# A change to a kernel

A Trainium2 kernel in Tile. Each change is traced through the code before it is run; then its result is given, and at the end why.

## The inputs

From the reference program:

~~~python
D_MODEL = 2048
BATCH = 1
SEQ = 256
DEPTH = 1
HEAD_DIM = 128
N_MIX_HEADS = D_MODEL // HEAD_DIM
A_HEADS = N_MIX_HEADS // 4
B_HEADS = (N_MIX_HEADS - A_HEADS) // 2
C_HEADS = N_MIX_HEADS - A_HEADS - B_HEADS
A_DK = HEAD_DIM
A_DV = HEAD_DIM
A_W = A_HEADS * A_DK
B_W = B_HEADS * HEAD_DIM
C_W = C_HEADS * HEAD_DIM
MIX_W = A_W + B_W + C_W
IN_SPLITS = [A_W, A_W, A_W, A_W, B_W, B_W, B_W, B_HEADS, C_W, C_W, C_W]
IN_COLS = sum(IN_SPLITS)
A_CHUNK = 64
B_Q_BLOCK = 128
C_BLOCK = 256
C_TOPK = 3
C_Q_BLOCK = 64
D_FF = 5632
CONV_W = 3
PLE_DIM = 256
EPS = 1e-6
TINY = 1e-30
NEG = -1e30
MIX_WIDTH = D_MODEL
ATTN_HEAD_DIM = 64
ATTN_WIDTH = MIX_WIDTH // 2
ATTN_HEADS = ATTN_WIDTH // ATTN_HEAD_DIM
DILATION_PATTERNS = ((128, 1), (512, 4), (2048, 16))
QBLK = 128
GLA_WIDTH = MIX_WIDTH - ATTN_WIDTH
GLA_HEADS = 4
GLA_KEY_WIDTH = GLA_WIDTH // 2
GLA_HEAD_DK = GLA_KEY_WIDTH // GLA_HEADS
GLA_HEAD_DV = GLA_WIDTH // GLA_HEADS
GLA_GATE_RANK = 16
GLA_GATE_TAU = 16.0
def setup_inputs(seed=0):
    out = dict(first_inputs(seed))
    for name, value in second_inputs(seed + 1).items():
        if name != "x":
            out[name + "_2"] = value
    return out
def setup_inputs(seed=0):
    import zlib
    import numpy as np
    out = dict(_drawn_inputs(seed))
    spreads = {}
    factors = {'attn_norm': 3.324,
     'fox_bf': 3.708,
     'hgrn_onorm': 7.82,
     'fox_qnorm': 8.0,
     'fox_knorm': 8.0,
     'moba_qnorm': 8.0,
     'moba_knorm': 8.0,
     'ffn_norm': 3.572,
     'conv_b': 8.0,
     'ple_norm': 200.0,
     'attn_norm_w_2': 4.369,
     'rel_bias_table_2': 13.458,
     'gla_gate_b_fwd_2': 6.519,
     'gla_gate_b_bwd_2': 6.834,
     'gla_norm_w_2': 22.958,
     'ffn_norm_w_2': 15.415,
     'final_norm_w_2': 22.344}
    for name, (base, spread) in spreads.items():
        noise = np.random.default_rng([zlib.crc32(name.encode()), seed]).standard_normal(out[name].shape)
        drawn = base * np.exp(spread * noise) if base else spread * noise
        out[name] = __import__('jax').numpy.asarray(drawn.astype(out[name].dtype))
    for name, factor in factors.items():
        out[name] = (out[name] * factor).astype(out[name].dtype)
    return out
~~~

## The kernel

This version passes the check below. Parts that the changes do not touch are left out, as marked.

~~~python
import math
from contextlib import ExitStack
from itertools import count
import numpy as np
import concourse.bass as bass
import concourse.tile as tile
from concourse import mybir
from concourse._compat import with_exitstack
F32 = mybir.dt.float32
F32R = mybir.dt.float32r
AF = mybir.ActivationFunctionType
ALU = mybir.AluOpType
AX = mybir.AxisListType
P = 128
T = 256
D = 2048
KT = D // P
NCH = D // 512
FF = 5632
KG = 2
EPS = 1e-6
TINY = 1e-30
NEG = -1e30
W_IN_SIZES = dict(aq=512, af=512, ai=512, ag=512, bq=768, bk=768, bv=768, bf=6, cq=768, ck=768, cv=768)
W_IN_ORDER = ["af", "aq", "ai", "ag", "bf", "bq", "bk", "bv", "cq", "ck", "cv"]
W_IN_WIDTHS = [512, 512, 512, 512, 262, 512, 512, 512, 512, 512, 512, 512, 512, 256]
# ... lines 27 to 29 left out
W_D = [512] * 4
W_FF = [512] * 11
class Weight:
    def __init__(self, ap, kt, widths):
        self.ap, self.kt, self.widths = ap, kt, widths
        self.base = [0]
        for n in widths:
            self.base.append(self.base[-1] + kt * P * n)
    def block(self, c, g):
        n = self.widths[c]
        sz = P * KG * n
        o = self.base[c] + g * sz
        return self.ap[o : o + sz].rearrange("(p f) -> p f", p=P)
@with_exitstack
def two_blocks_kernel(ctx: ExitStack, tc: tile.TileContext, A: dict, out: bass.AP):
    nc = tc.nc
    sb = ctx.enter_context(tc.tile_pool(name="sb", bufs=1))
    ps = ctx.enter_context(tc.tile_pool(name="ps", bufs=4, space=bass.MemoryType.PSUM))
    dr = ctx.enter_context(tc.tile_pool(name="dr", bufs=1, space=bass.MemoryType.DRAM))
    uid = count()
    def new(shape, tag, bufs, dt=F32):
        return sb.tile(shape, dt, tag=tag, bufs=bufs, name=f"{tag}_{next(uid)}")
    def t4k(dt=F32):
        return new([P, 1024], "t4k", 4, dt)
    def t2k():
        return new([P, 512], "t2k", 8)
    def t1k():
        return new([P, T], "t1k", 6)
    def col(n):
        return new([P, n], f"col{n}", 8)
    def chunk_tile(dt=F32):
        return new([P, 2, 512], "pj", 8, dt)
    def psum(tag="tp"):
        return ps.tile([P, 512], F32, tag=tag, bufs=4, name=f"{tag}_{next(uid)}")
    act, dve, pe, pool = nc.scalar.activation, nc.vector, nc.tensor, nc.gpsimd
    W = {
        "in": Weight(A["w_in"], 16, W_IN_WIDTHS),
        "out": Weight(A["w_out"], 16, W_D),
        "gate": Weight(A["w_gate"], 16, W_FF),
        "up": Weight(A["w_up"], 16, W_FF),
        "down": Weight(A["w_down"], 44, W_D),
        "pgate": Weight(A["w_ple_gate"], 16, W_D),
        "pproj": Weight(A["w_ple_proj"], 2, W_D),
        "in2": Weight(A["w_in_2"], 16, W_IN2_WIDTHS),
        "out2": Weight(A["w_out_2"], 16, W_D),
        "gate2": Weight(A["w_gate_2"], 16, W_FF),
        "up2": Weight(A["w_up_2"], 16, W_FF),
        "down2": Weight(A["w_down_2"], 44, W_D),
    }
    loads, ahead = count(), [False]
    def load_weight(w, c, g):
        deep = ahead[0] and next(loads) % 7 > 2
        raw = new([P, KG * 512], "t4k", 4) if deep else new([P, KG * 512], "raw", 3)
        nc.sync.dma_start(raw[:, : KG * w.widths[c]], w.block(c, g))
        return raw
    ident = new([P, P], "ident", 1)
# ... lines 86 to 98 left out
    CONV = [cols[:, 64 + 44 * i : 108 + 44 * i] for i in range(3)]
    CONVB = cols[:, 196:240]
    FQN, FKN, MQN, MKN = (cols[:, 240 + i : 241 + i] for i in range(4))
    mhalf = new([P, 16], "mhalf", 1)
    dve.memset(mhalf, -0.5)
    def split_weight(w, c, g, tiles=None):
        n = KG * w.widths[c]
        raw = early.pop(0) if early else load_weight(w, c, g)
        hi, lo = tiles or (new([P, KG * 512], "whi", 5, F32R), new([P, KG * 512], "wlo", 5, F32R))
        with tc.high_priority():
            act(hi[:, :n], raw[:, :n], AF.Copy)
            dve.tensor_tensor(lo[:, :n], raw[:, :n], hi[:, :n].bitcast(F32), op=ALU.subtract)
        return hi, lo
    side, tick = [], [0]
    def add_side(gen, after=0):
        side.append([tick[0] + after, gen])
    def pump(width=2):
        tick[0] += 1
        for entry in [e for e in side if e[0] <= tick[0]][:width]:
            wait = next(entry[1], None)
            if wait is None:
                side.remove(entry)
            else:
                entry[0] = tick[0] + wait
    def three_products(o, xhi, xlo, m, wh, wl, first, last):
        tok = slice(m * P, (m + 1) * P)
        pe.matmul(o, xhi[:, tok], wh, start=first, stop=False)
        pe.matmul(o, xhi[:, tok], wl, start=False, stop=False)
        pe.matmul(o, xlo[:, tok], wh, start=False, stop=last)
    def product(w, c, xs, k0=0, order=None, width=2):
        n = w.widths[c]
        acc = [psum("acc"), psum("acc")]
        groups = order if order is not None else list(range(len(xs) // KG))
        for gi, g in enumerate(groups):
            while any(x is None for x in xs[g * KG : g * KG + KG]):
                pump()
            hi, lo = split_weight(w, c, k0 // KG + g)
            for j in range(KG):
                xhi, xlo = xs[g * KG + j]
                first = gi == 0 and j == 0
                last = gi == len(groups) - 1 and j == KG - 1
                wh, wl = hi[:, j * n : (j + 1) * n], lo[:, j * n : (j + 1) * n]
                for m in range(2):
                    three_products(acc[m][:, :n], xhi, xlo, m, wh, wl, first, last)
            pump(width)
        return acc
    def stationary(src, tag, scale=None):
        hi = new([P, T], tag, 32, F32R)
        lo = new([P, T], tag, 32, F32R)
        if scale is None:
            act(hi, src, AF.Copy)
            dve.tensor_tensor(lo, src, hi.bitcast(F32), op=ALU.subtract)
        else:
            act(hi, src, AF.Copy, scale=scale)
            dve.scalar_tensor_tensor(lo, src, scale, hi.bitcast(F32), ALU.mult, ALU.subtract)
        return hi, lo
    def transpose_pair(views, dst=None):
        t = psum() if dst is None else dst
        for m, v in enumerate(views):
            pe.transpose(t[:, m * P : (m + 1) * P], v, ident)
        return t[:, :T]
    def norm_chunk(c, g, st):
        rows = [h[c][:, m] for m in range(2)]
        if st.rho is not None:
            rows = [t2k(), t2k()]
            for m in range(2):
                act(rows[m], h[c][:, m], AF.Copy, scale=st.rho[:, m : m + 1])
        for kk in range(4):
            if kk == 2:
                yield 1
            k = c * 4 + kk
            t = transpose_pair([rows[m][:, kk * P : (kk + 1) * P] for m in range(2)])
            st.xs[k] = stationary(t, "xT", g[:, k : k + 1])
        for m in range(2):
            junk = t2k()
            act(junk, h[c][:, m], AF.Square, accum_out=st.ssq[:, m, c : c + 1])
        if c == NCH - 1:
            token_r(st)
    class NormState:
        def __init__(self, rho=None):
            self.rho = rho
            self.ssq = new([P, 2, NCH], "ssq", 2)
            self.xs = [None] * KT
            self.r = new([P, 2], "r2", 2)
    def rsqrt_mean(ss, n, count_):
        ms = new([P, 16], "ms", 4)
        r = new([P, 16], "rs", 8)
        dve.tensor_scalar(ms[:, :n], ss, 1.0 / count_, EPS, ALU.mult, ALU.add)
        pool.tensor_tensor(r[:, :n], ms[:, :n], mhalf[:, :n], op=ALU.pow)
        return r[:, :n]
    def token_r(st):
        ss = new([P, 2], "ss2", 2)
        dve.tensor_reduce(ss, st.ssq, AX.X, ALU.add)
        ms = new([P, 2], "ms2", 2)
        dve.tensor_scalar(ms, ss, 1.0 / D, EPS, ALU.mult, ALU.add)
        pool.tensor_tensor(st.r, ms, mhalf[:, :2], op=ALU.pow)
        if st.rho is not None:
            inv = new([P, 2], "rinv", 2)
            dve.reciprocal(inv, st.rho)
            dve.tensor_tensor(st.r, st.r, inv, op=ALU.mult)
    def evacuate(acc, r, n=512, func=AF.Copy, dst=None):
        t = chunk_tile() if dst is None else dst
        for m in range(2):
            act(t[:, m, :n], acc[m][:, :n], func, scale=r[:, m : m + 1])
        return t
    def load_const(name, n, tag):
        t = new([P, n], tag, 1, A[name].dtype)
        nc.sync.dma_start(t[:, : A[name].shape[1]], A[name])
        return t
    def load_matrix(name, n, tag):
        src = A[name]
        t = new([P, n], tag, 1, F32R)
        w = src.shape[1]
        for o in range(0, w, 1024):
            e = min(o + 1024, w)
            raw = new([P, KG * 512], "raw", 3)
            nc.sync.dma_start(raw[:, : e - o], src[:, o:e])
            dve.tensor_copy(t[:, o:e], raw[:, : e - o])
        return t
    def load_row(ap, n, tag, bufs):
        t = new([P, n], tag, bufs)
        nc.sync.dma_start(t[:, : ap.shape[0]], ap.partition_broadcast(P))
        return t
# ... lines 222 to 224 left out
    xs, r = st.xs, st.r
# ... lines 226 to 233 left out
    dve.tensor_tensor(sm, sm, sm, op=ALU.subtract)
    lb, oml = t2k(), t2k()
    new([P, 16], "pad0", 1)
    def lower_bounds():
        t = psum()
        for j in range(4):
            pe.matmul(t[:, j * P : (j + 1) * P], sm[:, j : j + 1].broadcast_to([P, P]), ident, start=True, stop=True)
        act(lb, t, AF.Copy)
        act(oml, t, AF.Copy, scale=-1.0, bias=1.0)
        yield 1
    mix = [None] * KT
# ... lines 245 to 249 left out
    add_side(lower_bounds(), 5)
    acc = product(w, 0, xs, width=1)
    new([P, 16], "pad1", 1)
    negr = new([P, 2], "negr", 1)
# ... lines 254 to 262 left out
    f, s = v3(t4k()), v3(t4k())
    hk = chunk_tile()
    for m in range(2):
        act(f[:, m], acc[m], AF.Sigmoid, scale=r[:, m : m + 1])
        act(hk[:, m], acc[m], AF.Sigmoid, scale=negr[:, m : m + 1])
    dve.tensor_tensor(hk, hk, bc2(oml), op=ALU.mult)
    dve.tensor_tensor(f, f, bc2(oml), op=ALU.mult)
# ... lines 270 to 274 left out
    dve.scalar_tensor_tensor(f, s, -50.0 * math.log(2.0) * 2.0**-50, f, ALU.mult, ALU.add)
    ghi, glo = chunk_tile(F32R), chunk_tile(F32R)
    act(ghi, f, AF.Copy)
    dve.tensor_tensor(glo, f, ghi.bitcast(F32), op=ALU.subtract)
    def hgrn_head(hh):
# ... lines 280 to 283 left out
        for m in range(2):
# ... lines 285 to 289 left out
            e = t4k().rearrange("p (l t) -> p l t", l=8)
            for half in range(2):
                d = psum()
                cs = slice(m * P + half * 512, m * P + (half + 1) * 512)
                pe.matmul(d, ghi[:, m, hs], hm[:, cs], start=True, stop=False)
                pe.matmul(d, glo[:, m, hs], hm[:, cs], start=False, stop=True)
                act(e[:, half * 4 : half * 4 + 4], d.rearrange("p (l t) -> p l t", l=4), AF.Exp)
            qh = t4k().rearrange("p (l t) -> p l t", l=8)
            qs, ks = (slice(0, 8), slice(0, 7)) if m else (slice(1, 8), slice(0, 8))
# ... lines 299 to 310 left out
            if m == 1:
                pe.matmul(ap1[:, 3 * P : 4 * P], kx, qh[:, xi], start=True, stop=True)
                ax = new([P, P], "kx", 4)
                act(ax, ap1[:, 3 * P : 4 * P], AF.Copy)
            am = t4k()
            dve.tensor_tensor(am[:, :512], ap0, hmask[:, :512], op=ALU.mult)
# ... lines 317 to 334 left out
        yield 2
        mix[hh] = stationary(transpose_pair([o_sb[:, m] for m in range(2)]), "hid")
    hq = evacuate(product(w, 1, xs), r, func=AF.Silu)
    hv = evacuate(product(w, 2, xs), r)
    for hh in range(4):
        add_side(hgrn_head(hh), 6 * hh)
    hg = evacuate(product(w, 3, xs), r, func=AF.Silu)
    for hh in range(4):
        gs = hg[:, :, hh * P : (hh + 1) * P]
        dve.tensor_tensor(gs, gs, onorm[:, None, :].broadcast_to([P, 2, P]), op=ALU.mult)
    def head_norm(t, o, n):
        nh = n // P
        v = t[:, :, o : o + n].rearrange("p m (h d) -> p m h d", d=P)
        sq = t4k()[:, : 2 * n].rearrange("p (m h d) -> p m h d", m=2, d=P)
        dve.tensor_tensor(sq, v, v, op=ALU.mult)
        ss = col(8)
        dve.tensor_reduce(ss[:, : 2 * nh].rearrange("p (m h) -> p m h", m=2), sq, AX.X, ALU.add)
        rr = rsqrt_mean(ss[:, : 2 * nh], 2 * nh, P).rearrange("p (m h) -> p m h", m=2)
        for m in range(2):
            dve.tensor_tensor(v[:, m], v[:, m], rr[:, m, :, None].broadcast_to([P, nh, P]), op=ALU.mult)
    def softmax_rows(lg, parts):
        nm, sm, rc = col(2), col(2), col(2)
        for m, (a, b) in enumerate(parts):
            dve.tensor_reduce(nm[:, m : m + 1], lg[:, a:b], AX.X, ALU.max, negate=True)
            act(lg[:, a:b], lg[:, a:b], AF.Exp, bias=nm[:, m : m + 1], accum_out=sm[:, m : m + 1])
        dve.reciprocal(rc, sm)
        for m, (a, b) in enumerate(parts):
            dve.tensor_scalar(lg[:, a:b], lg[:, a:b], rc[:, m : m + 1], None, ALU.mult)
    def causal_weights(pts, i, qv, kv, gq, gk, make_bias):
        sub, btile = make_bias()
        qT, kT = t1k(), t1k()
        act(qT, transpose_pair(qv), AF.Copy, scale=gq)
        act(kT, transpose_pair(kv), AF.Copy, scale=gk)
        yield 1
        sp = psum()
        pe.matmul(sp[:, 0:P], qT[:, 0:P], kT[:, 0:P], start=True, stop=True)
        pe.matmul(sp[:, P : 3 * P], qT[:, P:T], kT, start=True, stop=True)
        lg = t2k()
        dve.scalar_tensor_tensor(
            lg[:, :384], sp[:, :384], P**-0.5, btile[:, :384], ALU.mult, ALU.subtract if sub else ALU.add
        )
        softmax_rows(lg, ((0, P), (P, 384)))
        yield 2
        pt = psum()
        for j in range(3):
            pe.transpose(pt[:, j * P : (j + 1) * P], lg[:, j * P : (j + 1) * P], ident)
        pts[i] = t2k()
        act(pts[i][:, :384], pt[:, :384], AF.Copy)
    def causal_values(pts, i, vv, idx):
        while pts[i] is None:
            yield 1
        o = psum()
        pe.matmul(o[:, 0:P], vv[0], pts[i][:, 0:P], start=True, stop=True)
        pe.matmul(o[:, P:T], vv[0], pts[i][:, P:T], start=True, stop=False)
        pe.matmul(o[:, P:T], vv[1], pts[i][:, T : 3 * P], start=False, stop=True)
        mix[idx] = stationary(o[:, :T], "hid")
    def tiles_of(t, o):
        return [t[:, m, o : o + P] for m in range(2)]
    c4 = evacuate(product(w, 4, xs), r, 262)
    lf = new([P, 2, 6], "lf", 1)
    dve.tensor_tensor(lf, c4[:, :, 0:6], fbf[:, None, 0:6].broadcast_to([P, 2, 6]), op=ALU.add)
    fa = new([P, 2, 6], "lfa", 1)
    dve.scalar_tensor_tensor(fa, lf, -1.0, lf, ALU.mult, ALU.min)
    act(fa, fa, AF.Exp)
    act(fa, fa, AF.Ln, bias=1.0)
    dve.scalar_tensor_tensor(lf, lf, 0.0, fa, ALU.min, ALU.subtract)
    head_norm(c4, 6, 256)
    fcum = new([P, 2, 6], "fcum", 1)
    def fox_cumsum():
        yield 1
        t = psum()
        pe.matmul(t[:, 0:6], umat, lf[:, 0], start=True, stop=True)
        pe.matmul(t[:, 6:12], ones, lf[:, 0], start=True, stop=False)
        pe.matmul(t[:, 6:12], umat, lf[:, 1], start=False, stop=True)
        dve.tensor_copy(fcum, t[:, 0:12].rearrange("p (m h) -> p m h", m=2))
    add_side(fox_cumsum())
    c5 = evacuate(product(w, 5, xs), r)
    head_norm(c5, 0, 512)
    c6 = evacuate(product(w, 6, xs), r)
    head_norm(c6, 0, 512)
    def fox_bias(hh):
        fb = psum()
        lb0 = lf[:, 0, hh : hh + 1].broadcast_to([P, P])
        lb1 = lf[:, 1, hh : hh + 1].broadcast_to([P, P])
        pe.matmul(fb[:, 0:P], lb0, umat, start=True, stop=True)
        pe.matmul(fb[:, P:T], lb0, ones, start=True, stop=False)
        pe.matmul(fb[:, P:T], lb1, umat, start=False, stop=True)
        bt = t2k()
        for m, (a, b) in enumerate(((0, P), (P, 384))):
            dve.scalar_tensor_tensor(
                bt[:, a:b], fb[:, : b - a], fcum[:, m, hh : hh + 1], foxmask[:, a:b], ALU.subtract, ALU.add
            )
        return True, bt
    def fox_weights(hh):
        q = tiles_of(c4, 6 + hh * P) if hh < 2 else tiles_of(c5, (hh - 2) * P)
        k = tiles_of(c6, hh * P) if hh < 4 else tiles_of(c7, (hh - 4) * P)
        add_side(causal_weights(fw_, hh, q, k, FQN, FKN, lambda: fox_bias(hh)), 4)
    fw_ = [None] * 6
    for hh in range(4):
        fox_weights(hh)
    c7 = evacuate(product(w, 7, xs), r)
    head_norm(c7, 0, 256)
    for hh in range(2):
        add_side(causal_values(fw_, hh, tiles_of(c7, 256 + hh * P), 4 + hh), 1)
    for hh in range(4, 6):
        fox_weights(hh)
    c8 = evacuate(product(w, 8, xs), r)
    for hh in range(2, 6):
        add_side(causal_values(fw_, hh, tiles_of(c8, (hh - 2) * P), 4 + hh), 1)
    def moba_bias(hh):
        bt = new([P, 384], "mbias", 2)
        nc.sync.dma_start(bt, A["moba_bias"][hh])
        return False, bt
    def moba_weights(hh):
        q = tiles_of(c9, hh * P) if hh < 4 else tiles_of(c10, (hh - 4) * P)
        k = tiles_of(c10, 256 + hh * P) if hh < 2 else tiles_of(c11, (hh - 2) * P)
        add_side(causal_weights(mw, hh, q, k, MQN, MKN, lambda: moba_bias(hh)), 4)
    mw = [None] * 6
    c9 = evacuate(product(w, 9, xs), r)
    head_norm(c9, 0, 512)
    c10 = evacuate(product(w, 10, xs), r)
    head_norm(c10, 0, 512)
    for hh in range(2):
        moba_weights(hh)
    c11 = evacuate(product(w, 11, xs), r)
    head_norm(c11, 0, 512)
    for hh in range(2, 6):
        moba_weights(hh)
    c12 = evacuate(product(w, 12, xs), r)
    for hh in range(4):
        add_side(causal_values(mw, hh, tiles_of(c12, hh * P), 10 + hh), 1)
    c13 = evacuate(product(w, 13, xs), r, 256)
    for hh in range(4, 6):
        add_side(causal_values(mw, hh, tiles_of(c13, (hh - 4) * P), 10 + hh), 1)
    def add_to_h(c, acc):
        for m in range(2):
            dve.tensor_tensor(h[c][:, m], h[c][:, m], acc[m], op=ALU.add)
    def residual_norm(w, xin, g, rho, order=None):
        st = NormState(rho)
        for c in range(NCH):
            add_to_h(c, product(w, c, xin, order=order if c == 0 else None))
            add_side(norm_chunk(c, g, st), 1)
        return st.xs, st.r
    ahead[0] = True
    xs, r = residual_norm(W["out"], mix, G_FFN, r)
    def strassen_operands(xs):
        sx = {}
        def make():
            for gp in MIXED:
                for k in range(gp * KG, gp * KG + KG):
                    while xs[k] is None or xs[k + 8] is None:
                        yield 1
                    yield 1
                    a, b = t1k(), t1k()
                    for t, (hi, lo) in ((a, xs[k]), (b, xs[k + 8])):
                        dve.tensor_tensor(t, hi.bitcast(F32), lo.bitcast(F32), op=ALU.add)
                    a11, a21, a12, a22 = a[:, :P], a[:, P:], b[:, :P], b[:, P:]
                    fm = t2k()
                    d, s2, s3, s4 = (fm[:, i * P : (i + 1) * P] for i in range(4))
                    dve.tensor_tensor(d, a21, a22, op=ALU.subtract)
                    dve.tensor_tensor(s2, d, a11, op=ALU.subtract)
                    dve.tensor_tensor(s3, a11, a21, op=ALU.subtract)
                    dve.tensor_tensor(s4, s2, a12, op=ALU.add)
                    x = chunk_tile(F32R)
                    act(x[:, 0], fm, AF.Copy)
                    dve.tensor_tensor(x[:, 1], fm, x[:, 0].bitcast(F32), op=ALU.subtract)
                    sx[k] = x
        add_side(make(), 1)
        return sx
    MIXED = (0, 2)
    def split_raw(raw):
        hi, lo = new([P, KG * 512], "whi", 5, F32R), new([P, KG * 512], "wlo", 5, F32R)
        act(hi, raw, AF.Copy)
        dve.tensor_tensor(lo, raw, hi.bitcast(F32), op=ALU.subtract)
        return hi, lo
    def pair_product(wa, wb, u, xs, sx):
        while any(k not in sx for gp in MIXED for k in range(gp * KG, gp * KG + KG)):
            pump()
        p1, q6, q5, q7 = (psum() for _ in range(4))
        p2, q4, q3, x22 = (psum("acc") for _ in range(4))
        ca, cb = chunk_tile(), chunk_tile()
        add, sub = ALU.add, ALU.subtract
        begun = set()
        def products(bank, st, wt, stop):
            (shi, slo), (hi, lo) = st, wt
            for j in range(KG):
                wh, wl = hi[:, j * 512 : (j + 1) * 512], lo[:, j * 512 : (j + 1) * 512]
                pe.matmul(bank, shi(j), wh, start=id(bank) not in begun, stop=False)
                begun.add(id(bank))
                pe.matmul(bank, shi(j), wl, start=False, stop=False)
                pe.matmul(bank, slo(j), wh, start=False, stop=stop and j == KG - 1)
        def plain(g, m):
            tok = slice(m * P, (m + 1) * P)
            return lambda j: xs[g * KG + j][0][:, tok], lambda j: xs[g * KG + j][1][:, tok]
        def mixed(gp, i):
            fs = slice(i * P, (i + 1) * P)
            return lambda j: sx[gp * KG + j][:, 0, fs], lambda j: sx[gp * KG + j][:, 1, fs]
        half = KT // KG // 2
        for gp in range(half):
            if gp not in MIXED:
                for w_, banks in ((wa, (p2, q4)), (wb, (q3, x22))):
                    for g in (gp, gp + half):
                        wt = split_weight(w_, u, g)
                        for m in range(2):
                            products(banks[m], plain(g, m), wt, g == KT // KG - 1)
                        if gp > MIXED[-1]:
                            pump(1)
                continue
            last = gp == MIXED[-1]
            b11, b12, b21, b22 = (load_weight(w_, u, g) for g in (gp, gp + half) for w_ in (wa, wb))
            with tc.high_priority():
                f11 = split_raw(b11)
                t1 = b11
                dve.tensor_tensor(t1, b11, b12, op=ALU.add)
                f21 = split_raw(b21)
                f22 = split_raw(b22)
                t3 = b12
                dve.tensor_tensor(t3, b12, b22, op=ALU.add)
            products(p1, plain(gp, 0), f11, last)
            products(p2, plain(gp + half, 0), f21, gp == half - 1)
            products(q3, mixed(gp, 3), f22, gp == half - 1)
            with tc.high_priority():
                ft1 = split_raw(t1)
                t2 = b22
                dve.tensor_tensor(t2, t1, b22, op=ALU.add)
                ft3 = split_raw(t3)
                t4 = b21
                dve.tensor_tensor(t4, t2, b21, op=ALU.add)
            products(q5, mixed(gp, 0), ft1, last)
            products(q7, mixed(gp, 2), ft3, last)
            with tc.high_priority():
                ft2 = split_raw(t2)
            products(q6, mixed(gp, 1), ft2, last)
            with tc.high_priority():
                ft4 = split_raw(t4)
            products(q4, plain(gp + half, 1), ft4, gp == half - 1)
            if last:
                act(ca[:, 0], p1, AF.Copy)
                dve.tensor_tensor(ca[:, 1], ca[:, 0], q6, op=add)
                dve.scalar_tensor_tensor(cb[:, 0], ca[:, 1], -1.0, q5, ALU.mult, add)
                dve.tensor_tensor(ca[:, 1], ca[:, 1], q7, op=add)
                dve.tensor_tensor(cb[:, 1], cb[:, 0], q7, op=sub)
        for t, bank in ((ca[:, 0], p2), (ca[:, 1], q4), (cb[:, 0], q3), (cb[:, 1], x22)):
            dve.tensor_tensor(t, t, bank, op=add)
        return ca, cb
    def conv_unit(u, xs, r, sx):
        if sx is None:
            gt = evacuate(product(W["gate"], u, xs), r)
            ut = evacuate(product(W["up"], u, xs), r)
        else:
            gt, ut = pair_product(W["gate"], W["up"], u, xs, sx)
            for t in (gt, ut):
                for m in range(2):
                    act(t[:, m], t[:, m], AF.Copy, scale=r[:, m : m + 1])
        def hidden(kk):
            i = u * 4 + kk
            t = psum()
            fs = slice(kk * P, (kk + 1) * P)
            tg = transpose_pair([gt[:, m, fs] for m in range(2)], t)
            tu = transpose_pair([ut[:, m, fs] for m in range(2)], t[:, T:])
            cv = t1k()
            act(cv, tg, AF.Identity, scale=CONV[2][:, i : i + 1], bias=CONVB[:, i : i + 1])
            dve.scalar_tensor_tensor(cv[:, 1:], tg[:, : T - 1], CONV[1][:, i : i + 1], cv[:, 1:], ALU.mult, ALU.add)
            dve.scalar_tensor_tensor(cv[:, 2:], tg[:, : T - 2], CONV[0][:, i : i + 1], cv[:, 2:], ALU.mult, ALU.add)
            act(cv, cv, AF.Gelu_apprx_tanh)
            dve.tensor_tensor(cv, cv, tu, op=ALU.mult)
            return stationary(cv, "hid")
        return hidden
    def swiglu_unit(u, xs, r, sx):
        if sx is None:
            sg = evacuate(product(W["gate2"], u, xs), r, func=AF.Silu)
            up = product(W["up2"], u, xs)
        else:
            sg, ut = pair_product(W["gate2"], W["up2"], u, xs, sx)
            for m in range(2):
                act(sg[:, m], sg[:, m], AF.Silu, scale=r[:, m : m + 1])
            up = [ut[:, m] for m in range(2)]
        for m in range(2):
            dve.scalar_tensor_tensor(sg[:, m], up[m], r[:, m : m + 1], sg[:, m], ALU.mult, ALU.mult)
        def hidden(kk):
            return stationary(transpose_pair([sg[:, m, kk * P : (kk + 1) * P] for m in range(2)]), "hid")
        return hidden
    def fill(hid, o, hidden, wait):
        if wait:
            yield 1
        for kk in range(4):
            hid[o + kk] = hidden(kk)
            yield 1
    def ffn(unit, down, xs, r, g):
        groups = [(0,), (1, 2), (3, 4), (5, 6), (7, 8)] + ([(9, 10)] if g is not None else [(9,), (10,)])
        prev = None
        st = NormState() if g is not None else None
        sx = strassen_operands(xs)
        def drain(u0, hid, chunks, last=False):
            for c in chunks:
                add_to_h(c, product(down, c, hid, k0=u0 * 4))
                if last:
                    add_side(norm_chunk(c, g, st), 1)
        for us in groups:
            hid = [None] * (4 * len(us))
            for i, u in enumerate(us):
                add_side(fill(hid, 4 * i, unit(u, xs, r, sx if u else None), u > 0))
                if prev is not None:
                    step = NCH // len(us)
                    drain(*prev, range(i * step, (i + 1) * step))
            prev = (us[0], hid)
        if g is None:
            return final_rows(down, *prev)
        drain(*prev, range(NCH), True)
        return st.xs, st.r
    xs, r = ffn(conv_unit, W["down"], xs, r, G_PLE)
    pt = v3(t2k())
    nc.sync.dma_start(pt, A["p"].rearrange("(m p) d -> p m d", p=P))
    px = [None, None]
    def ple_input():
        for k in range(2):
            px[k] = stationary(transpose_pair([pt[:, m, k * P : (k + 1) * P] for m in range(2)]), "hid")
            yield 1
    add_side(ple_input())
    st = NormState()
    for c in range(NCH):
        acc = product(W["pgate"], c, xs)
        sg = chunk_tile()
        for m in range(2):
            act(sg[:, m], acc[m], AF.Sigmoid, scale=r[:, m : m + 1])
        acc = product(W["pproj"], c, px)
        for m in range(2):
            dve.tensor_tensor(sg[:, m], sg[:, m], acc[m], op=ALU.mult)
            dve.tensor_tensor(h[c][:, m], h[c][:, m], sg[:, m], op=ALU.add)
        add_side(norm_chunk(c, G_ATTN2, st), 1)
    xs, r = st.xs, st.r
    tbl = new([33, 16], "tbl", 1)
    dve.memset(tbl, 1.0)
    nc.sync.dma_start(tbl[0:32], A["rel_bias_table_2"])
    oh = new([33, 512], "t2k", 8)
    nc.sync.dma_start(oh, A["mod_onehot"])
    vdr = dr.tile([16, 512], F32, name="vdr")
    def mod_bias_rows():
        yield 1
        vps = psum()
        pe.matmul(vps[0:16], tbl, oh, start=True, stop=True)
        vec = new([16, 512], "t2k", 8)
        act(vec, vps[0:16], AF.Copy)
        nc.sync.dma_start(vdr, vec)
    add_side(mod_bias_rows())
    ahead[0] = False
    mix = [None] * KT
    w = W["in2"]
    gm = load_matrix("gla_m", 1152, "cm")
    gmask = load_const("gla_mask", 896, "cmask")
    gw = new([17, 2, 512], "t4k", 4)
    nc.sync.dma_start(gw, A["gla_w"])
    c0 = evacuate(product(w, 0, xs), r, 288)
    rq = new([P, 2], "rq", 1)
    dve.tensor_scalar(rq, r, P**-0.5, None, ALU.mult)
    la = [None, None]
    def gla_gate(dd):
        lrt = new([17, T], "t1k", 6)
        dve.memset(lrt, 1.0)
        yield 1
        t = psum()
        for m in range(2):
            pe.transpose(t[0:16, m * P : (m + 1) * P], c0[:, m, dd * 16 : dd * 16 + 16], ident)
        dve.tensor_copy(lrt[0:16], t[0:16, :T])
        yield 1
        z, e = v3(t4k()), v3(t4k())
        for m in range(2):
            zp = psum()
            pe.matmul(zp, lrt[:, m * P : (m + 1) * P], gw[:, dd], start=True, stop=True)
            act(z[:, m], zp, AF.Copy)
        dve.scalar_tensor_tensor(e, z, -1.0, z, ALU.mult, ALU.min)
        act(e, e, AF.Exp)
        act(e, e, AF.Ln, bias=1.0)
        dve.scalar_tensor_tensor(z, z, 0.0, e, ALU.min, ALU.subtract)
        ghi, glo = chunk_tile(F32R), chunk_tile(F32R)
        act(ghi, z, AF.Copy)
        dve.tensor_tensor(glo, z, ghi.bitcast(F32), op=ALU.subtract)
        la[dd] = ghi, glo
    for dd in range(2):
        add_side(gla_gate(dd), 2 * dd)
    def split_evacuate(c, lo, hi):
        acc = product(w, c, xs)
        t = chunk_tile()
        for (a, b), (scale, func) in (((0, 256), lo), ((256, 512), hi)):
            for m in range(2):
                act(t[:, m, a:b], acc[m][:, a:b], func, scale=scale[:, m : m + 1])
        return t
    def gla_weights(pts, hh):
        hs = slice(hh * P, (hh + 1) * P)
        kv_ = tiles_of(c0, 32 + hh * P) if hh < 2 else tiles_of(c1, (hh - 2) * P)
        qv_ = tiles_of(c1, 256 + hh * P) if hh < 2 else tiles_of(c2, (hh - 2) * P)
        yield 3
        at = pts[hh] = t2k()
        cross0 = t1k()
        for m in range(2):
            qk = psum()
            pe.transpose(qk[:, 0:P], qv_[m], ident)
            pe.transpose(qk[:, P:T], kv_[m], ident)
            ig, il, ix, ineg = (0, 1, 2, 3) if m else (2, 3, 1, 0)
            ea = t4k().rearrange("p (d l t) -> p d l t", d=2, l=4)
            qa = t4k().rearrange("p (d l t) -> p d l t", d=2, l=4)
            qs, ks = (slice(0, 3), slice(1, 4)) if m else (slice(1, 4), slice(0, 4))
            for dd in range(2):
                d = psum()
                cs = slice(dd * 512 + m * P, dd * 512 + m * P + 384)
                pe.matmul(d[:, :384], la[dd][0][:, m, hs], gm[:, cs], start=True, stop=False)
                pe.matmul(d[:, :384], la[dd][1][:, m, hs], gm[:, cs], start=False, stop=True)
                e, q_ = ea[:, dd], qa[:, dd]
                d3 = d[:, :384].rearrange("p (l t) -> p l t", l=3)
                act(e[:, 1 - m : 4 - m], d3, AF.Exp)
                act(e[:, ineg], d3[:, 1 - m], AF.Exp, scale=-1.0)
                dve.tensor_tensor(q_[:, qs], e[:, qs], qk[:, None, 0:P].broadcast_to([P, 3, P]), op=ALU.mult)
                kb = qk[:, None, P:T].broadcast_to([P, ks.stop - ks.start, P])
                dve.tensor_tensor(e[:, ks], e[:, ks], kb, op=ALU.mult)
            yield 2
            ap_ = psum()
            for dd in range(2):
                b = dd * T
                pe.matmul(ap_[:, b : b + P], ea[:, dd, ineg], qa[:, dd, ig], start=True, stop=True)
                pe.matmul(ap_[:, b + P : b + T], ea[:, dd, il], qa[:, dd, il], start=True, stop=True)
            am = t2k()
            dve.tensor_tensor(am, ap_, gmask[:, :512], op=ALU.mult)
            dve.tensor_reduce(at[:, m * P : (m + 1) * P], am.rearrange("p (l t) -> p t l", l=4), AX.X, ALU.add)
            if m == 0:
                act(cross0[:, 0:P], ea[:, 0, ix], AF.Copy)
                act(cross0[:, P:T], qa[:, 1, ix], AF.Copy)
            else:
                cp = psum()
                pe.matmul(cp[:, 0:P], cross0[:, 0:P], qa[:, 0, ix], start=True, stop=True)
                pe.matmul(cp[:, P:T], ea[:, 1, ix], cross0[:, P:T], start=True, stop=True)
                act(at[:, T:512], cp[:, :T], AF.Copy)
            yield 1
    def gla_values(pts, hh, vt, vo, gt, go):
        while pts[hh] is None:
            yield 1
        at = pts[hh]
        vm = [vt[:, m, vo : vo + T] for m in range(2)]
        ss = col(2)
        os_ = new([P, 2, T], "t2k", 8)
        for m in range(2):
            o = psum()
            pe.matmul(o[:, :T], at[:, m * P : (m + 1) * P], vm[m], start=True, stop=False)
            cross = at[:, T : 3 * P] if m else at[:, 3 * P : 512]
            pe.matmul(o[:, :T], cross, vm[1 - m], start=False, stop=True)
            act(os_[:, m], o[:, :T], AF.Copy)
            junk = t1k()
            act(junk, os_[:, m], AF.Square, accum_out=ss[:, m : m + 1])
        ro = rsqrt_mean(ss, 2, T)
        for m in range(2):
            dve.scalar_tensor_tensor(
                os_[:, m], os_[:, m], ro[:, m : m + 1], gt[:, m, go : go + T], ALU.mult, ALU.mult
            )
        yield 2
        for j in range(2):
            mix[8 + 2 * hh + j] = stationary(
                transpose_pair([os_[:, m, j * P : (j + 1) * P] for m in range(2)]), "hid"
            )
    def gain(t, o, hh):
        g = load_row(A["gla_norm_w_2"][hh * T : (hh + 1) * T], 384, "mbias", 2)
        v = t[:, :, o : o + T]
        dve.tensor_tensor(v, v, g[:, None, :T].broadcast_to([P, 2, T]), op=ALU.mult)
    copy_r, copy_rq, silu_r = (r, AF.Copy), (rq, AF.Copy), (r, AF.Silu)
    c1 = split_evacuate(1, copy_r, copy_rq)
    gw_ = [None] * 4
# ... lines 799 to 815 left out
    def mod_at(hp, which):
        o = which * 1024 + hp * P + 256
        return mc[o // 512], o % 512
    def mod_bias(hh):
        bt = new([P, 384], *(("mbias", 2), ("mbias", 2), ("foxmask", 1), ("cmask", 1))[hh % 4])
        row = vdr[hh : hh + 1, :]
        nc.sync.dma_start(bt, bass.AP(row.tensor, row.offset, [[1, P], [1, 384]]))
        return bt
    def mod_weights(all_pts, hp):
        (qc, qo), (kc, ko) = mod_at(hp, 0), mod_at(hp, 1)
        bts = [mod_bias(hp * 2 + a) for a in range(2)]
        qT, kT = t1k(), t1k()
        act(qT, transpose_pair(tiles_of(qc, qo)), AF.Copy)
        act(kT, transpose_pair(tiles_of(kc, ko)), AF.Copy)
        yield 1
        pts = all_pts[hp] = chunk_tile()
        sps = [psum(), psum()]
        for m in range(2):
# ... lines 834 to 839 left out
        for a in range(2):
            bt = bts[a]
            lg = t2k()
            for m in range(2):
                ms = slice(m * T, (m + 1) * T)
# ... lines 845 to 850 left out
        for a in range(2):
            pt = psum()
            for kb in range(2):
                for m in range(2):
# ... lines 855 to 858 left out
                    )
            act(pts[:, a], pt, AF.Copy)
    def mod_values(all_pts, hp):
        while all_pts[hp] is None:
# ... lines 863 to 866 left out
        for kb in range(2):
            for a in range(2):
# ... lines 869 to 874 left out
                )
        mix[hp] = stationary(o[:, :T], "hid")
    mc = [c6]
    for c in (7, 8):
# ... lines 879 to 891 left out
    for hp in range(2, 6):
        add_side(mod_values(pw, hp), 1)
    mc.append(evacuate(product(w, 12, xs), r, 256))
    for hp in range(6, 8):
        add_side(mod_values(pw, hp), 1)
    ahead[0] = True
    xs, r = residual_norm(W["out2"], mix, G_FFN2, r, order=[4, 5, 6, 7, 0, 1, 2, 3])
    def final_rows(down, u0, hid):
        ahead[0] = False
        ov = out.rearrange("(m p) d -> m p d", p=P)
        tags = [("pj", 8)] * 8 + [("t4k", 4)] * 4 + [("whi", 5)] * 2 + [("wlo", 5)] * 2
        store = [new([P, KG * 512], t, n, F32R) for t, n in tags]
        blocks, gains = {}, []
        while any(x is None for x in hid):
            pump()
        for m in range(2):
            ss = new([P, NCH], "ssf", 2)
            for c in range(NCH):
                acc = psum("acc")
                if m == 0:
                    fw = new([P, 512], "t2k", 8)
                    nc.sync.dma_start(fw, A["final_norm_w_2"][c * 512 : (c + 1) * 512].partition_broadcast(P))
                    gains.append(fw)
                for g in range(2):
# ... lines 916 to 918 left out
                    for j in range(KG):
                        wh, wl = hi[:, j * 512 : (j + 1) * 512], lo[:, j * 512 : (j + 1) * 512]
                        three_products(acc, *hid[g * KG + j], m, wh, wl, g + j == 0, g + j == 2)
                hm_ = h[c][:, m]
                dve.tensor_tensor(hm_, hm_, acc, op=ALU.add)
                act(t2k(), hm_, AF.Square, accum_out=ss[:, c : c + 1])
                if c < NCH - 1:
                    dve.tensor_tensor(hm_, hm_, gains[c], op=ALU.mult)
# ... lines 927 to 929 left out
            for c in range(NCH):
                hm_ = h[c][:, m]
                if c == 0:
                    act(hm_, hm_, AF.Copy, scale=rr)
                elif c < NCH - 1:
                    dve.tensor_scalar(hm_, hm_, rr, None, ALU.mult)
# ... lines 936 to 939 left out
def _pack(w, widths, parts=None):
    if parts is not None:
        w = np.concatenate([w[:, a:b] for a, b in parts], axis=1)
    k = w.shape[0]
    out, o = [], 0
    for n in widths:
        b = w[:, o : o + n].reshape(k // (P * KG), KG, P, n).transpose(0, 2, 1, 3)
        out.append(np.ascontiguousarray(b).reshape(-1))
        o += n
    return np.concatenate(out)
def _column_parts(sizes, order):
    off, o = {}, 0
    for name, n in sizes.items():
        off[name] = (o, o + n)
        o += n
    return [off[name] for name in order]
def _constants():
# ... lines 957 to 960 left out
    lev, masks = [], []
    for half in (64, 32, 16, 8, 4, 2, 1):
        mid = (t // (2 * half)) * 2 * half + half
        lev.append(np.where(t >= mid, (j >= mid) & (j <= t), (j > t) & (j < mid)))
        smid = (j // (2 * half)) * 2 * half + half
        masks.append((smid == mid) & (j < mid) & (t >= mid))
    c["hg_m"] = np.concatenate([j > t] + lev + [j <= t], axis=1).astype(f)
# ... lines 968 to 975 left out
    same = (j // 64) == (t // 64)
# ... lines 977 to 988 left out
    mult = (n <= 64).astype(int) + (rel % 4 == 0) + (rel % 16 == 0)
# ... lines 990 to 1024 left out
def kernel(**inputs):
# ... lines 1026 to 1029 left out
    aps = {
        n[3:]: nc.dram_tensor(n, v.shape, mybir.dt.from_np(v.dtype), kind="ExternalInput").ap()
        for n, v in arrays.items()
    }
    out = nc.dram_tensor("out", (T, D), F32, kind="ExternalOutput").ap()
    with tile.TileContext(nc) as tc:
        two_blocks_kernel(tc, aps, out)
    res = run_bass_kernel_spmd(nc, [arrays], core_ids=[0])
    return res.results[0]["out"].reshape(1, T, D)
~~~

## The check

Each version is built for the chip and then run in the instruction-level simulator with its race detector on. The run must end, and the outputs must be finite and agree with the reference within bounds. A version can fail by a data race, a semaphore race, a deadlock, NaN or inf, wrong values, a read of memory that it has not written, or a refusal by the build. The simulator fills memory that was never written with NaN and refuses most reads of bytes that still belong to an earlier tile. Tile gives a tile its slot at its first write; tiles of one tag take their slots in the order in which the code first writes them, while other ready work may be reordered; a deadlock over slots is found when the kernel is built.

## Change 1, to the kernel above

~~~diff
--- before.py
+++ after.py
@@ -501,7 +501,7 @@
                     sx[k] = x
         add_side(make(), 1)
         return sx
-    MIXED = (0, 2)
+    MIXED = (0, 1, 2)
     def split_raw(raw):
         hi, lo = new([P, KG * 512], "whi", 5, F32R), new([P, KG * 512], "wlo", 5, F32R)
         act(hi, raw, AF.Copy)
@@ -512,7 +512,6 @@
             pump()
         p1, q6, q5, q7 = (psum() for _ in range(4))
         p2, q4, q3, x22 = (psum("acc") for _ in range(4))
-        ca, cb = chunk_tile(), chunk_tile()
         add, sub = ALU.add, ALU.subtract
         begun = set()
         def products(bank, st, wt, stop):
@@ -542,33 +541,32 @@
                 continue
             last = gp == MIXED[-1]
             b11, b12, b21, b22 = (load_weight(w_, u, g) for g in (gp, gp + half) for w_ in (wa, wb))
+            t1, t2, t3, t4 = b11, b22, b12, b21
+            nc.gpsimd.dma_start(t3, wb.block(u, gp + half), accum_op=add)
             with tc.high_priority():
                 f11 = split_raw(b11)
-                t1 = b11
-                dve.tensor_tensor(t1, b11, b12, op=ALU.add)
+            nc.gpsimd.dma_start(t1, wb.block(u, gp), accum_op=add)
+            with tc.high_priority():
                 f21 = split_raw(b21)
                 f22 = split_raw(b22)
-                t3 = b12
-                dve.tensor_tensor(t3, b12, b22, op=ALU.add)
             products(p1, plain(gp, 0), f11, last)
             products(p2, plain(gp + half, 0), f21, gp == half - 1)
             products(q3, mixed(gp, 3), f22, gp == half - 1)
             with tc.high_priority():
+                ft3 = split_raw(t3)
                 ft1 = split_raw(t1)
-                t2 = b22
-                dve.tensor_tensor(t2, t1, b22, op=ALU.add)
-                ft3 = split_raw(t3)
-                t4 = b21
-                dve.tensor_tensor(t4, t2, b21, op=ALU.add)
+                dve.tensor_tensor(t2, t1, b22, op=add)
+            products(q7, mixed(gp, 2), ft3, last)
             products(q5, mixed(gp, 0), ft1, last)
-            products(q7, mixed(gp, 2), ft3, last)
             with tc.high_priority():
+                dve.tensor_tensor(t4, t2, b21, op=add)
                 ft2 = split_raw(t2)
             products(q6, mixed(gp, 1), ft2, last)
             with tc.high_priority():
                 ft4 = split_raw(t4)
             products(q4, plain(gp + half, 1), ft4, gp == half - 1)
             if last:
+                ca, cb = chunk_tile(), chunk_tile()
                 act(ca[:, 0], p1, AF.Copy)
                 dve.tensor_tensor(ca[:, 1], ca[:, 0], q6, op=add)
                 dve.scalar_tensor_tensor(cb[:, 0], ca[:, 1], -1.0, q5, ALU.mult, add)
~~~

### Trace

1. The diff, in order.
   - `MIXED = (0, 1, 2)`: `make()` in `strassen_operands` now fills sx[0..5], six `chunk_tile(F32R)` tiles of tag "pj" (8 slots), where (0, 2) filled four. In `pair_product`, gp 1 moves from the plain to the mixed branch.
   - `ca, cb = chunk_tile(), chunk_tile()` moves from the top to `if last:`.
   - `t1, t2, t3, t4` become aliases of b11, b22, b12, b21. Two `nc.gpsimd.dma_start(..., accum_op=add)` replace the VectorE adds that formed t1 and t3.
   - The `tensor_tensor` for t2 stays; the one for t4 moves after the q7 and q5 products. The ft3/ft1 splits and q7/q5 products swap order.

2. Accumulating DMAs: are the sums right? The loads come as g in (gp, gp+4), then wa, wb, so b11 = wa[gp], b12 = wb[gp], b21 = wa[gp+4], b22 = wb[gp+4]. `nc.gpsimd.dma_start(t3, wb.block(u, gp + half), accum_op=add)` gives b12 + b22. `dma_start(t1, wb.block(u, gp), accum_op=add)` gives b11 + b12. Both match the removed adds. Shapes are [128, 1024] on both sides, since every width in W_FF is 512. Accumulation issued from GpSimd is the path that the Trainium skill (DMA: Bandwidth & Descriptors) assigns to SWDGE.

3. Accumulating DMAs: could an accumulate meet the first load's bytes in flight? That page warns that the accumulate reads its destination and writes later, so the earlier DMA's semaphore must be waited for. Here the destination is the very tile `raw` that `nc.sync.dma_start` wrote, so the dependency is a tracked write-after-write on one tile, and Tile emits the wait. `f11 = split_raw(b11)` reads b11 before the t1 accumulate in program order, a tracked write-after-read. b12 has no other reader before t3. Closed.

4. t2 and t4: `dve.tensor_tensor(t2, t1, b22, op=add)` overwrites b22 after f22 has been split from it, and t3's sum comes from DRAM, not b22. t4 = t2 + b21 overwrites b21 after f21. ft2 reads t2 with t2 unchanged by the t4 add. Values hold.

5. Accumulation flags: `start=id(bank) not in begun`. p1, q5, q6, q7 stop at `last`, gp 2. p2, q4, q3 begin at gp 0 and receive their stop from plain g = 7. x22 is first touched in plain gp 3, g = 3, where start is true. All four blocks contribute once. Closed.

6. Raw tiles: four loads at a time draw on "raw" (3) and "t4k" (4). The counter modulo 7 sends residues 0 to 2 to "raw" and 3 to 6 to "t4k", so any four successive loads hold at most 3 "raw" and 4 "t4k". Earlier holders are read by earlier code. Closed.

7. "pj" slots: how many are held when ca is first written in unit 1 of the first ffn? In `ffn`, `sx = strassen_operands(xs)` registers make() with after=1, then unit 0 runs `product(gate)` and `product(up)`, each with 8 groups and one pump per group, 16 pumps. The chunk-3 norm side is also due at the first pump; it sets xs[12], xs[13] there and xs[14], xs[15] on the second. make() yields once per k: k = 0 at pump 1, sx[0] written at pump 2, and so on to sx[5] at pump 7. So all six sx tiles exist well before unit 0 ends. They are read by every later unit's `mixed(gp, i)`, so they are held throughout.

8. Unit 0's results: `gt = evacuate(...)`, `ut = evacuate(...)` each take a "pj" tile. Their readers are the transposes in `hidden`, emitted only by `fill(hid, 0, ...)`, which `add_side` registers after unit(0) returns. `prev` is None, so no drain runs, and no pump takes place. Held: 6 + 2 = 8 of 8 slots.

9. Unit 1 starts at once: `while any(k not in sx ...)` is false, so that loop pumps nothing. gp 0, 1 and 2 are mixed; the mixed branch has no pump. The only pumps, `if gp > MIXED[-1]: pump(1)`, are in gp 3. Hence `act(ca[:, 0], p1, AF.Copy)` in gp 2 is written before any `hidden` call of unit 0. ca needs a ninth "pj" slot.

10. Is there a way out by reordering? Can the unit 0 transposes be scheduled ahead of ca's write? `hidden` takes `t = psum()`, tag "tp", 4 bufs. p1, q6, q5, q7 are four "tp" tiles first written earlier in code order, so they occupy all four. p1 is released only after `act(ca[:, 0], p1, ...)`, q6 after the add into ca, q5 and q7 after the writes to cb. A later "tp" tile cannot be first written before them. So: ca waits for the release of gt or ut; that release waits for the transposes of `hidden`; those wait for a "tp" bank; that bank waits for ca's write. A closed cycle.

11. Does moving `ca, cb` later help? A slot is given at the first write, which was in gp 2 before the change as well, so the move alters nothing. The old count agrees: 4 sx + 2 (gt, ut) + 2 (ca, cb) = 8, exactly the tag's slots. The new count is 10.

12. Remaining place: unit 2 after unit 1 has the same pressure. Drain gives two products of two groups, 4 pumps, while `fill` with wait needs 5 to emit kk = 3. So a further cycle would form there.

13. Weighing: the DMA accumulates, sums and flags close. The slot cycle rests on printed counts and holds on every schedule, since tag order fixes both "pj" and "tp". The forecast is a deadlock over slots, found while the kernel is built.

Verdict before the run: it deadlocks (chance of passing: 4 in 100).

### Result

The version deadlocked.

~~~text
DeadlockException: Deadlock detected!
Tile mbias_2850_12446 (needed by I-12447, InstDMACopy from kernel.py::220) is waiting for a slot of tag 'mbias' of pool 'sb' (bufs=2); all of that tag's slots are held by mbias_2807_12255, mbias_2849_12443.
Tile pj_1140_4717 (needed by I-4719, InstActivation from kernel.py::570) is waiting for a slot of tag 'pj' of pool 'sb' (bufs=8); all of that tag's slots are held by pj_1011_4140, pj_1018_4170, pj_1025_4200, pj_1032_4230, pj_1039_4260, pj_1046_4290, pj_1050_4311, pj_1077_4460.
Tile tp_1145_4742 (needed by I-4743, InstMatmult from kernel.py::158) is waiting for a slot of tag 'tp' of pool 'ps' (bufs=4); all of that tag's slots are held by tp_1078_4463, tp_1079_4464, tp_1080_4465, tp_1081_4466.
Tile whi_1212_5011 (needed by I-5013, InstActivation from kernel.py::507) is waiting for a slot of tag 'whi' of pool 'sb' (bufs=5); all of that tag's slots are held by whi_1173_4868, whi_1176_4886, whi_1185_4923, whi_1192_4956, whi_1210_5006.
Tile t4k_1227_5085 (needed by I-5086, InstDMACopy from kernel.py::83) is waiting for a slot of tag 't4k' of pool 'sb' (bufs=4); all of that tag's slots are held by t4k_1206_4997, t4k_1207_4999, t4k_1225_5081, t4k_1226_5083.
Tile raw_1243_5163 (needed by I-5164, InstDMACopy from kernel.py::83) is waiting for a slot of tag 'raw' of pool 'sb' (bufs=3); all of that tag's slots are held by raw_1208_5001, raw_1209_5003, raw_1224_5079.
If the tiles on a line above must be live at the same time, raise bufs= for their tag or give some of them another tag.
  line 1033, in kernel: with tile.TileContext(nc) as tc:
~~~

## Trying a fix

Steps 7 to 12 found it. I-4719 at line 570 is ca's write, needing pj_1140 while six sx tiles, gt and ut hold tag pj. I-4743's transpose needs tp_1145 while tp_1078 to tp_1081 are p1, q6, q5 and q7. Pending hidden calls must precede these banks.

~~~diff
--- before.py
+++ after.py
@@ -509,5 +509,5 @@
         return hi, lo
     def pair_product(wa, wb, u, xs, sx):
-        while any(k not in sx for gp in MIXED for k in range(gp * KG, gp * KG + KG)):
+        while side:
             pump()
         p1, q6, q5, q7 = (psum() for _ in range(4))
~~~

An empty side list means that make() has filled sx and that the previous unit's four hidden calls are written before p1, so gt and ut can leave: 6 + 2 = 8 "pj" tiles. The same holds at unit 2. "hid" still peaks at 32 tiles, and no space is added. The risks are a side that never ends, a slot wait hidden so far, and the rounding of a third mixed group. A pass is likely. Chance of passing: 82 in 100.

The patched version passed the check.

The run confirms that the patch cures the fault for the check; it was not run on a chip. The cause's "must precede these banks" holds only while `ca` and `cb` stay in "pj"; another tag with room would also do. Even in "pj" the word "must" is too strong: two more "pj" slots, if SBUF has room, would break the cycle, and so would `hidden` calls written before the last of the four "tp" banks is first written. With the patch, a previous unit's `hidden` calls are no longer written in gp 3 of `pair_product`: the four pumps in gp 3 now find `side` empty.

## Why change 1 failed

The rule is that a tile gets its slot at its first write, and that tiles of one tag are first written in code order. A cycle forms when the holders' last readers need a slot, here a PSUM bank, that cannot be freed before the blocked write. Before the change 4 + 2 + 2 = 8 fitted "pj" exactly, with no slot to spare. The third mixed group makes it 6 + 2 + 2 = 10, and the placing of the pumps in `pair_product` with the order of its "tp" banks turns the shortage into a cycle.

On a chip. The build stops while the instructions are being ordered, so no program exists and nothing reaches a chip.

The trace in hindsight. The forecast was right. Steps 7 to 10 decided it, and they hold.

Step 12's further cycle was not run on its own: drain gives 4 pumps, and kk = 3 needs a fifth. The patched version supplies that pump before unit 2's banks are first written, because `while side:` goes on until the list is empty.

The failing build left the accumulating DMAs of steps 2 and 3 untested; the patched version keeps them and passed. No step rested on left-out lines.

To carry over. When a change lengthens a list of tiles that stay live across units, such as sx under `MIXED`, add up every tile of that tag live at the next first write, and check whether the holders' readers need a slot of any tag, such as a PSUM bank, that cannot be freed before the blocked write.
